# A change to a kernel

A Trainium2 kernel in Tile. Each change is traced through the code before it is run; then its result is given, and at the end why.

## The reference

~~~python
import jax, jax.numpy as jnp
from jax import lax
import numpy as np
D_MODEL = 1024
BATCH = 1
SEQ = 1024
DEPTH = 1
N_HEADS = 8
HEAD_DIM = 64
ATTN_WIDTH = N_HEADS * HEAD_DIM
N_IDX_HEADS = 8
IDX_DIM = 64
TOPK_MAX = 256
Q_BLOCK = 128
CONV_CH = 512
CONV_KERNEL = 31
D_FF = -(-8 * D_MODEL // (3 * 256)) * 256
PLE_DIM = 256
EPS = 1e-6
IN_SIZES = (ATTN_WIDTH, ATTN_WIDTH, ATTN_WIDTH, N_IDX_HEADS * IDX_DIM, IDX_DIM,
            N_IDX_HEADS, 2 * CONV_CH, D_MODEL, D_MODEL)
IN_WIDTH = sum(IN_SIZES)
kernel_name = "hybrid_dsa_conformer_gated_block"
def _split_points():
    pts, acc = [], 0
    for s in IN_SIZES[:-1]:
        acc += s
        pts.append(acc)
    return pts
def rms_norm(x, g):
    xf = x.astype(jnp.float32)
    y = xf * lax.rsqrt(jnp.mean(xf * xf, axis=-1, keepdims=True) + EPS)
    return (y * g.astype(jnp.float32)).astype(x.dtype)
def layer_norm(x, g, b):
    xf = x.astype(jnp.float32)
    mu = jnp.mean(xf, axis=-1, keepdims=True)
    var = jnp.mean(jnp.square(xf - mu), axis=-1, keepdims=True)
    y = (xf - mu) * lax.rsqrt(var + EPS)
    return (y * g.astype(jnp.float32) + b.astype(jnp.float32)).astype(x.dtype)
def dsa_attention(q, k, v, qi, ki, wi, topk):
    B, S, H, D = q.shape
    nb = S // Q_BLOCK
    key_pos = jnp.arange(S)
    q = q * (D ** -0.5)
    wi = wi * (N_IDX_HEADS ** -0.5)
    def block(n):
        t0 = n * Q_BLOCK
        qb = lax.dynamic_slice_in_dim(q, t0, Q_BLOCK, axis=1)
        qib = lax.dynamic_slice_in_dim(qi, t0, Q_BLOCK, axis=1)
        wib = lax.dynamic_slice_in_dim(wi, t0, Q_BLOCK, axis=1)
        qpos = t0 + jnp.arange(Q_BLOCK)
        causal = key_pos[None, :] <= qpos[:, None]
        rel = jax.nn.relu(jnp.einsum('bqhd,bsd->bqhs', qib, ki).astype(jnp.float32)
                          * (IDX_DIM ** -0.5))
        score = jnp.einsum('bqhs,bqh->bqs', rel, wib.astype(jnp.float32))
        score = jnp.where(causal[None], score, -jnp.inf)
        _, idx = lax.top_k(score, topk)
        ksel = jax.vmap(lambda kb, ib: kb[ib])(k, idx)
        vsel = jax.vmap(lambda vb, ib: vb[ib])(v, idx)
        logits = jnp.einsum('bqhd,bqkhd->bqhk', qb, ksel).astype(jnp.float32)
        valid = idx <= qpos[None, :, None]
        logits = jnp.where(valid[:, :, None, :], logits, -jnp.inf)
        probs = jax.nn.softmax(logits, axis=-1).astype(v.dtype)
        return jnp.einsum('bqhk,bqkhd->bqhd', probs, vsel)
    out = lax.map(block, jnp.arange(nb))
    return out.transpose(1, 0, 2, 3, 4).reshape(B, S, H * D)
def conformer_conv(u, conv_w, conv_b, ln_g, ln_b):
    a, g = jnp.split(u, 2, axis=-1)
    glu = a * jax.nn.sigmoid(g)
    y = lax.conv_general_dilated(
        glu, conv_w.astype(glu.dtype), window_strides=(1,),
        padding=[(CONV_KERNEL - 1, 0)],
        dimension_numbers=('NWC', 'WIO', 'NWC'),
        feature_group_count=CONV_CH)
    y = y + conv_b
    y = layer_norm(y, ln_g, ln_b)
    return jax.nn.silu(y)
def setup_inputs(seed: int = 0) -> dict:
    key = jax.random.key(seed)
    ks = jax.random.split(key, 24)
    f32 = jnp.float32
    def nrm(k, shape, fan_in):
        return jax.random.normal(k, shape, f32) * (fan_in ** -0.5)
    def gain(k, shape):
        return 1.0 + 0.01 * jax.random.normal(k, shape, f32)
    L = DEPTH
    return {
        "x": jax.random.normal(ks[0], (BATCH, SEQ, D_MODEL), f32),
        "p": jax.random.normal(ks[1], (DEPTH, BATCH, SEQ, PLE_DIM), f32),
        "g_mix": gain(ks[2], (L, D_MODEL)),
        "w_in": nrm(ks[3], (L, D_MODEL, IN_WIDTH), D_MODEL),
        "g_q": gain(ks[4], (L, HEAD_DIM)),
        "g_k": gain(ks[5], (L, HEAD_DIM)),
        "conv_w": nrm(ks[6], (L, CONV_KERNEL, 1, CONV_CH), CONV_KERNEL),
        "conv_b": 0.01 * jax.random.normal(ks[7], (L, CONV_CH), f32),
        "conv_ln_g": gain(ks[8], (L, CONV_CH)),
        "conv_ln_b": 0.01 * jax.random.normal(ks[9], (L, CONV_CH), f32),
        "w_attn_o": nrm(ks[10], (L, ATTN_WIDTH, D_MODEL), ATTN_WIDTH),
        "w_conv_o": nrm(ks[11], (L, CONV_CH, D_MODEL), CONV_CH),
        "w_out": nrm(ks[12], (L, D_MODEL, D_MODEL), D_MODEL),
        "g_ffn": gain(ks[13], (L, D_MODEL)),
        "w_ffn_gate": nrm(ks[14], (L, D_MODEL, D_FF), D_MODEL),
        "w_ffn_up": nrm(ks[15], (L, D_MODEL, D_FF), D_MODEL),
        "w_ffn_down": nrm(ks[16], (L, D_FF, D_MODEL), D_FF),
        "g_ple": gain(ks[17], (L, D_MODEL)),
        "w_ple_gate": nrm(ks[18], (L, D_MODEL, D_MODEL), D_MODEL),
        "w_ple_proj": nrm(ks[19], (L, PLE_DIM, D_MODEL), PLE_DIM),
    }
def reference(x, p, g_mix, w_in, g_q, g_k, conv_w, conv_b, conv_ln_g, conv_ln_b,
              w_attn_o, w_conv_o, w_out, g_ffn, w_ffn_gate, w_ffn_up, w_ffn_down,
              g_ple, w_ple_gate, w_ple_proj):
    B, S, _ = x.shape
    topk = min(TOPK_MAX, S // 4)
    pts = _split_points()
    for i in range(DEPTH):
        h = rms_norm(x, g_mix[i])
        proj = h @ w_in[i]
        q, k, v, qi, ki, wi, conv_in, gate_a, gate_c = jnp.split(proj, pts, axis=-1)
        q = rms_norm(q.reshape(B, S, N_HEADS, HEAD_DIM), g_q[i])
        k = rms_norm(k.reshape(B, S, N_HEADS, HEAD_DIM), g_k[i])
        v = v.reshape(B, S, N_HEADS, HEAD_DIM)
        qi = qi.reshape(B, S, N_IDX_HEADS, IDX_DIM)
        attn = dsa_attention(q, k, v, qi, ki, wi, topk)
        conv = conformer_conv(conv_in, conv_w[i], conv_b[i],
                              conv_ln_g[i], conv_ln_b[i])
        merged = (jax.nn.sigmoid(gate_a) * (attn @ w_attn_o[i])
                  + jax.nn.sigmoid(gate_c) * (conv @ w_conv_o[i]))
        x = x + merged @ w_out[i]
        hf = rms_norm(x, g_ffn[i])
        x = x + (jax.nn.silu(hf @ w_ffn_gate[i]) * (hf @ w_ffn_up[i])) @ w_ffn_down[i]
        hp = rms_norm(x, g_ple[i])
        x = x + jax.nn.sigmoid(hp @ w_ple_gate[i]) * (p[i] @ w_ple_proj[i])
    return x
_first_inputs = setup_inputs
def setup_inputs(seed=0):
    import zlib
    import numpy as np
    out = dict(_first_inputs(seed))
    spreads = {}
    factors = {}
    for name, (base, spread) in spreads.items():
        noise = np.random.default_rng([zlib.crc32(name.encode()), seed]).standard_normal(out[name].shape)
        drawn = base * np.exp(spread * noise) if base else spread * noise
        out[name] = __import__('jax').numpy.asarray(drawn.astype(out[name].dtype))
    for name, factor in factors.items():
        out[name] = (out[name] * factor).astype(out[name].dtype)
    return out
_narrow_inputs = setup_inputs
def setup_inputs(seed=0):
    out = dict(_narrow_inputs(seed))
    wider = {'g_mix': 9.93,
     'g_q': 12.0,
     'g_k': 12.0,
     'conv_b': 9.81,
     'conv_ln_g': 12.0,
     'conv_ln_b': 12.0,
     'g_ffn': 9.35,
     'g_ple': 12.0}
    for name, times in wider.items():
        mean = out[name].mean()
        out[name] = (mean + times * (out[name] - mean)).astype(out[name].dtype)
    return out
_drawn_inputs = setup_inputs
def setup_inputs(seed=0):
    import zlib
    import numpy as np
    out = dict(_drawn_inputs(seed))
    spreads = {}
    factors = {'g_q': 7.135, 'g_k': 6.148, 'g_ple': 3.017}
    for name, (base, spread) in spreads.items():
        noise = np.random.default_rng([zlib.crc32(name.encode()), seed]).standard_normal(out[name].shape)
        drawn = base * np.exp(spread * noise) if base else spread * noise
        out[name] = __import__('jax').numpy.asarray(drawn.astype(out[name].dtype))
    for name, factor in factors.items():
        out[name] = (out[name] * factor).astype(out[name].dtype)
    return out
~~~

## The kernel

This version passes the check below. Parts that the changes do not touch are left out, as marked.

~~~python
from contextlib import ExitStack
import numpy as np
import concourse.bacc as bacc
import concourse.bass as bass
import concourse.tile as tile
from concourse import mybir
from concourse._compat import with_exitstack
from concourse.bass_utils import run_bass_kernel_spmd
from concourse.masks import make_identity
F32 = mybir.dt.float32
FR = mybir.dt.float32r
BF16 = mybir.dt.bfloat16
F16 = mybir.dt.float16
I32 = mybir.dt.int32
AF = mybir.ActivationFunctionType
ALU = mybir.AluOpType
PSUM = bass.MemoryType.PSUM
DRAM = bass.MemoryType.DRAM
P = 128
S = 1024
D = 1024
H = 512
NH = 8
HD = 64
CC = 512
TAPS = 31
TOPK = 256
EPS = 1e-6
BIG = 3.0e38
NEG = -1.0e30
PSCALE = 4096.0
UNITS = 38
WBUFS = 3
RAWS = 2
SQ_N = (2, 2, 2, 2, 0, 0, 0, 0)
IX1 = (0, 0, 1, 1, 1, 1, 1, 1)
IXT = (0, 2, 2, 2, 2, 2, 3, 3)
MIX = 'iitci' * 8
C_T1, C_T2, C_C = (2, 2, 2), (0, 1, 1), (0, 4, 4)
G_C = (3, 4) * 8
K_T1, K_T2, K_C, K_D = (3, 50, 50, 50), (1, 1, 2, 50), (3, 3, 3, 3), (5, 5, 5, 5)
V_C, V_D, V_NORM = (3, 4, 4, 60), (4, 6, 6, 60), (0, 0, 0, 1)
FILL = (2, 2, 2, 2, 2, 1, 1, 1)
CHUNKS = ((0, 1), (2, 3, 4, 5), (6, 7, 8, 9), (10, 11, 12, 13), (14, 15, 16, 17), (18, 19, 20, 21))
DOWN = [0, 2, 6, 10, 14, 18]
V_MIX, V_FFN, V_PLE = 0, 8, 16
V_GQ, V_GK = 24, 25
V_CB, V_LG, V_LB = 26, 30, 34
V_CW = 38
V_N = 38 + 4 * TAPS
@with_exitstack
def tile_layer(ctx: ExitStack, tc: tile.TileContext, A, out):
    nc = tc.nc
    pe, dve, act, pool, sp = nc.tensor, nc.vector, nc.scalar, nc.gpsimd, nc.sync
    cp = ctx.enter_context(tc.tile_pool(name="const", bufs=1))
    up = ctx.enter_context(tc.tile_pool(name="units", bufs=UNITS))
    wp = ctx.enter_context(tc.tile_pool(name="weights", bufs=WBUFS))
    gp = ctx.enter_context(tc.tile_pool(name="psg", bufs=2, space=PSUM))
    mp = ctx.enter_context(tc.tile_pool(name="psm", bufs=3, space=PSUM))
    fp = ctx.enter_context(tc.tile_pool(name="psf", bufs=1, space=PSUM))
    dp = ctx.enter_context(tc.tile_pool(name="spill", bufs=1, space=DRAM))
    cnt = [0]
    def nm(s):
        cnt[0] += 1
        return f"{s}_{cnt[0]}"
    def U(name="u", dt=F32, shape=(P, S)):
        return up.tile(list(shape), dt, tag="u", name=nm(name))
    def C(shape, dt=F32, name="c"):
        n = nm(name)
        return cp.tile(list(shape), dt, tag=n, name=n)
    def PG():
        return gp.tile([P, S], F32, tag="g", name=nm("g"))
    def PM(shape=(P, 512)):
        return mp.tile(list(shape), F32, tag="m", name=nm("m"))
# ... lines 75 to 77 left out
    ones = C((P, 1), name="ones")
    pool.memset(ones, 1.0)
    mhalf = C((P, 64), name="mhalf")
    pool.memset(mhalf, -0.5)
    headsel = C((P, 2), name="headsel")
    pool.memset(headsel, 0.0)
    for u in range(2):
        pool.memset(headsel[64 * u:64 * u + 64, u:u + 1], 1.0)
    def pump(gen, k=1):
        for _ in range(k):
            next(gen, None)
    def chain(*gens):
        for g in gens:
            yield from g
    def mv(dst, src):
        sp.dma_start(dst.bitcast(F32), src.bitcast(F32))
    def vec(c):
        return vecs[:, c:c + 1]
    def load_w(src):
        n = src.shape[-1]
        raw = wp.tile([P, S], F32, tag="raw", name=nm("raw"), bufs=RAWS)[:, :n]
        sp.dma_start(raw, src)
        return raw
    def split_w(raw, lo_eng):
        n = raw.shape[-1]
        hi = wp.tile([P, S], FR, tag="whi", name=nm("whi"))[:, :n]
        lo = wp.tile([P, S], FR, tag="wlo", name=nm("wlo"))[:, :n]
        act.activation(hi, raw, AF.Copy)
        lo_eng.tensor_tensor(lo, raw, hi.bitcast(F32), op=ALU.subtract)
        return hi, lo
    HV = [slice(0, 512), slice(512, 1024)]
    plan, loaded, made = [], [], []
    def want(name, i=None, eng=None):
        plan.append((name, i, eng or pool))
    def load(n):
        while len(loaded) < min(n, len(plan)):
            n_, i_, _ = plan[len(loaded)]
            loaded.append(load_w(A[n_] if i_ is None else A[n_][i_]))
    def stage(n):
        while len(made) < min(n, len(plan)):
            load(len(made) + 1)
            made.append(split_w(loaded[len(made)], plan[len(made)][2]))
    def weights(name, i=None, ahead=2):
        at_ = weights.at
        assert plan[at_][:2] == (name, i), (plan[at_], name, i)
        stage(at_ + ahead)
        load(at_ + ahead + 1)
        weights.at += 1
        t = made[at_]
        made[at_] = None
        return t
    weights.at = 0
    def split_x(hi, lo, x, lo_eng=None):
        act.activation(hi, x, AF.Copy)
        (lo_eng or dve).tensor_tensor(lo, x, hi.bitcast(F32), op=ALU.subtract)
    def gemm(groups, W, X, k0=0, k1=None, fill=None, per=()):
        K = len(W)
        for k in range(k0, K if k1 is None else k1):
            if fill is not None:
                pump(fill, per[k])
            for t, (wi, xi) in enumerate(((0, 0), (0, 1), (1, 0))):
                for ps, sl in groups:
                    pe.matmul(ps, lhsT=W[k][wi], rhs=X[k][xi][:, sl],
                              start=(k == 0 and t == 0), stop=(k == K - 1 and t == 2))
    def halves(ps):
        return [(ps[:, 0:512], slice(0, 512)), (ps[:, 512:1024], slice(512, 1024))]
    def wk(wt, K, off=0, width=P, stride=P):
        return [(wt[0][:, off + k * stride: off + k * stride + width],
                 wt[1][:, off + k * stride: off + k * stride + width]) for k in range(K)]
    def rstd_of(sumsq_ps, scale, width):
        ms = up.tile([P, 64], F32, tag="s64", name=nm("ms"), bufs=4)[:, :width]
        dve.tensor_scalar(ms, sumsq_ps, scale, EPS, op0=ALU.mult, op1=ALU.add)
        r = up.tile([P, 64], F32, tag="s64", name=nm("r"), bufs=4)[:, :width]
        pool.tensor_tensor(r, ms, mhalf[:, :width], op=ALU.pow)
        return r
    def colsum(x, tbs):
        ps = PM()
        for i, tb in enumerate(tbs):
            pe.matmul(ps[:, i:i + 1], lhsT=x[:, tb * P:(tb + 1) * P], rhs=ones,
                      start=True, stop=True)
        return ps[:, :len(tbs)]
    def replicate(r, n):
        reps = []
        for h in range(0, n, 4):
            ps = PM()
            for i in range(4):
                pe.transpose(ps[:, i * P:(i + 1) * P], r[:, h + i:h + i + 1].to_broadcast([P, P]), ident)
            reps.append(ps)
        return reps
    def accum_sq(ss, x, sl):
        sq = U("sq")
        act.activation(sq[:, sl], x[:, sl], AF.Square)
        if ss[0] is None:
            ss[0] = sq
        else:
            dve.tensor_tensor(ss[0][:, sl], ss[0][:, sl], sq[:, sl], op=ALU.add)
    def rms_stats(acc, hs):
        tbs = list(range(hs[0] * 4, hs[-1] * 4 + 4))
        return rstd_of(colsum(acc, tbs), 1.0 / D, len(tbs))
    def rms_apply(xs, gcol, hs, HI, LO, r):
        sl = slice(hs[0] * 512, hs[-1] * 512 + 512)
        rep = replicate(r, 4 * len(hs))
        h, prev = None, None
        for k in range(len(xs) + 1):
            if k < len(xs):
                h = U("h")
                for r_, hf in zip(rep, hs):
                    s_ = HV[hf]
                    dve.scalar_tensor_tensor(h[:, s_], xs[k][:, s_], vec(gcol + k), r_, op0=ALU.mult, op1=ALU.mult)
            if prev is not None:
                split_x(HI[k - 1][:, sl], LO[k - 1][:, sl], prev[:, sl], pool if k % 2 else dve)
            prev = h
            yield
    for i in range(2):
        want("w_pp", i, pool if i else dve)
    want("w_kiwi")
    for i in range(4):
        want("w_qi", i)
    for i in range(4):
        want("w_ca", i)
        want("w_cg", i)
    for n in range(8):
        want("w_ga", n)
        want("w_gc", n)
    for name in ("w_k", "w_v", "w_q", "w_co", "w_ao"):
        for i in range(4):
            want(name, i, dve if name in ("w_q", "w_v") else pool)
    for i in range(16):
        want("w_out", i % 8, dve)
    for ci, fs in enumerate(CHUNKS):
        for f in fs * (2 if ci == 0 else 1):
            want("w_fg", f, dve)
            want("w_fu", f, dve)
        for i in list(range(len(fs))) * (2 if ci == len(CHUNKS) - 1 else 1):
            want("w_fd", DOWN[ci] + i, dve)
    for i in range(16):
        want("w_pg", i % 8, dve)
    xs = []
    spill_pw = []
# ... lines 217 to 222 left out
    def x_loads(n):
        for _ in range(n):
            t = U("x")
            sp.dma_start(t, A["xT"][len(xs)])
            xs.append(t)
    def pw_block(n, pT, then):
        ps = PG()
        wt = wk(ppw[n // 4], 2, off=(n % 4) * 256)
        if n:
            gemm(halves(ps), wt, pT)
        else:
            for h in halves(ps):
                gemm([h], wt, pT)
        then()
        o = U("pw")
        if n in (1, 3):
            dve.tensor_copy(o, ps)
        else:
            act.activation(o, ps, AF.Copy)
        d = dp.tile([P, S], F32, tag=f"pw{n}", name=nm("pw"))
        sp.dma_start(d, o)
        spill_pw.append(d)
    def start():
        pin = [[U("p")[:, 0:512] for _ in range(2)] for _ in HV]
        ws = [slice(0, 256), slice(256, 1024)]
        raws = [U("pw"), wp.tile([P, S], F32, tag="raw", name=nm("raw"), bufs=RAWS)]
        for i in range(2):
            sp.dma_start(pin[i][0], A["pT"][0][:, HV[i]])
            sp.dma_start(raws[i][:, ws[i]], A["w_pp"][0][:, ws[i]])
            sp.dma_start(pin[i][1], A["pT"][1][:, HV[i]])
        loaded.append(None)
        x_loads(4)
        load(2)
# ... lines 256 to 258 left out
        whi, wlo = (wp.tile([P, S], FR, tag=t, name=nm(t)) for t in ("whi", "wlo"))
        made.append((whi, wlo))
        pT = [(U("phi", FR), U("plo", FR)) for _ in range(2)]
        for i, sl in enumerate(HV):
            split_x(whi[:, ws[i]], wlo[:, ws[i]], raws[i][:, ws[i]])
            for k in range(2):
                split_x(pT[k][0][:, sl], pT[k][1][:, sl], pin[i][k], pool if i else dve)
        ppw.append(weights("w_pp", 0, 1))
        acc = [None]
        sqs = list(xs)
        def between(n):
            if n == 2:
                stage(2)
            for _ in range(SQ_N[n]):
                accum_sq(acc, sqs.pop(0), slice(0, S))
        for n in range(8):
            if n == 4:
                ppw.append(weights("w_pp", 1, 1))
            pw_block(n, pT, lambda: between(n))
            if n == 4:
                r0 = rms_stats(acc[0], (0, 1))
                dve.tensor_tensor(gqk, vec(V_GQ), vec(V_GK), op=ALU.mult)
            if n == 5:
                stage(3)
# ... lines 283 to 288 left out
            if n >= 5:
                pump(ap_)
        return ap_
    kih = U("kih", FR)
    kil = U("kil", FR)
    wiT = U("wiT")
    def first_blocks(ap_):
# ... lines 296 to 301 left out
        for k in range(8):
            if k == 5:
                stage(5)
                load(6)
            pump(ap_, 1 if k < 7 else 9)
            if k < 5:
                gemm(gk, wk_, hT, k, k + 1)
                gemm(qi_groups(pq), wk(wq, 8), hT, k, k + 1)
        gemm(gk, wk_, hT, 5)
        act.activation(kih[0:64], ps[0:64], AF.Copy)
        dve.tensor_tensor(kil[0:64], ps[0:64], kih[0:64].bitcast(F32), op=ALU.subtract)
        mv(kih[64:128], kih[0:64])
# ... lines 314 to 317 left out
    def qi_groups(ps):
        return [(ps[:, 0, 0:384], slice(256, 640)), (ps[:, 1, 0:384], slice(640, 1024))]
    def qi_out(j, ps):
        hi, lo = U("qih", FR), U("qil", FR)
        hv = hi[:, 0:768].rearrange("p (a b) -> p a b", a=2)
        lv = lo[:, 0:768].rearrange("p (a b) -> p a b", a=2)
        act.activation(hv, ps[:, :, 0:384], AF.Copy)
        dve.tensor_tensor(lv, ps[:, :, 0:384], hv.bitcast(F32), op=ALU.subtract)
        for u in range(2):
            q = qis[2 * j + u]
            rows = slice(64 * u, 64 * u + 64)
            mv(q[0:64, 0:768], hi[rows, 0:768])
            mv(q[64:128, 0:768], lo[rows, 0:768])
    keep = C((P, P), name="keep")
    pool.memset(keep, BIG)
    pool.affine_select(out=keep, in_=keep, pattern=[[-1, P]], compare_op=ALU.is_ge,
                       fill=-BIG, base=0, channel_multiplier=1)
    bias = {b: C((P, P * (b + 1)), BF16, name="bias") for b in range(8)}
    for b in range(2):
        pool.memset(bias[b], 0.0)
        blk = bias[b][:, P * b: P * b + P]
        pool.affine_select(out=blk, in_=blk, pattern=[[-1, P]], compare_op=ALU.is_ge,
                           fill=NEG, base=0, channel_multiplier=1)
    YB = list(range(2, 8))
    yt = {}
    for bs in ((7,), (6,), (5,), (4, 2), (3,)):
        t = U("Y")
        at_ = 0
        for b in bs:
            yt[b] = t[:, at_:at_ + P * (b + 1)]
            at_ += P * (b + 1)
    def ysl(b):
        return yt[b]
    def spans(n):
        n = max(n, 256)
        return (1, n) if n <= 512 else (2, n // 2)
    def view(ps, n):
        a, w = spans(n)
        return ps.rearrange("p (a b) -> p a b", a=2)[:, 0:a, 0:w]
    def idx_head(b, h):
        n = P * (b + 1)
        a, w = spans(n)
        for i in range(a):
            ks = slice(i * w, (i + 1) * w)
            ps = PM()[:, :w]
            for t, kk in enumerate((kih, kil)):
                pe.matmul(ps, lhsT=qis[h][:, P * b - 256: P * b - 128], rhs=kk[:, ks], start=(t == 0), stop=(t == 1))
            y = ysl(b)[:, ks]
            rel = U("rel")[:, :w]
            act.activation(rel, ps, AF.Relu, scale=HD ** -0.5)
            if h == 0:
                dve.tensor_scalar(y, rel, wi[:, b, 0:1], None, op0=ALU.mult)
            else:
                dve.scalar_tensor_tensor(y, rel, wi[:, b, h:h + 1], y, op0=ALU.mult, op1=ALU.add)
        if h == NH - 1:
            d = ysl(b)[:, P * b:]
            dve.tensor_tensor(d, d, keep, op=ALU.min)
    def idx_scores(bs, hs):
        for h in hs:
            for b in bs:
                idx_head(b, h)
                yield
    ix1 = [idx_scores((7, 6, 5), (2 * j, 2 * j + 1)) for j in range(4)]
    ix2 = idx_scores((4, 3, 2), range(NH))
    qis = [U("qis", FR) for _ in range(NH)]
    def qi_block(j):
        wt = weights("w_qi", j)
        ps = PG().rearrange("p (a b) -> p a b", a=2)
        gemm(qi_groups(ps), wk(wt, 8), hT, fill=ix1[j - 2] if j > 1 else None, per=IX1)
        if j == 1:
            pw = PM()
            for tb in range(8):
                pe.transpose(pw[:, tb * 8:tb * 8 + 8], wiT[0:8, tb * P:(tb + 1) * P], ident[0:8, 0:8])
            dve.tensor_scalar(wi.rearrange("p a b -> p (a b)"), pw[:, 0:64], float(NH) ** -0.5, None, op0=ALU.mult)
        qi_out(j, ps)
    junk = C((P, S), BF16, name="junk")
    gteq = C((P, 2 * S), BF16, name="gteq")
    def topk(YB):
        nb = len(YB)
        cn = C((P, nb), name="cn")
        sg = C((P, nb), name="sg")
        kk = C((P, nb), name="kk")
        nv = C((P, nb), name="nv")
        cur = C((P, nb), name="cur")
        tr = C((P, nb), name="tr")
        tk = C((P, nb), name="tk")
        for i, b in enumerate(YB):
            pool.memset(nv[:, i:i + 1], float(P * (b + 1) - 2 * TOPK + 1))
        pool.memset(cur, 0.0)
        for i, b in enumerate(YB):
            dve.tensor_scalar(junk[:, :P * (b + 1)], ysl(b), 0.0, 0.0, op0=ALU.is_ge, op1=ALU.add,
                              accum_out=cn[:, i:i + 1])
        dve.tensor_scalar(tr, cn, float(TOPK), None, op0=ALU.is_ge)
        dve.tensor_scalar(sg, tr, 2.0, -1.0, op0=ALU.mult, op1=ALU.add)
        dve.tensor_tensor(kk, tr, nv, op=ALU.mult)
        dve.tensor_scalar(kk, kk, float(TOPK), None, op0=ALU.add)
        for i, b in enumerate(YB):
            dve.tensor_scalar(ysl(b), ysl(b), sg[:, i:i + 1], None, op0=ALU.mult)
        yield
        for bit in range(30, -1, -1):
            dve.tensor_scalar(tr.bitcast(I32), cur.bitcast(I32), 1 << bit, None, op0=ALU.bitwise_or)
            for i, b in enumerate(YB):
                dve.tensor_scalar(junk[:, :P * (b + 1)], ysl(b), tr[:, i:i + 1], 0.0, op0=ALU.is_lt, op1=ALU.add,
                                  accum_out=cn[:, i:i + 1])
            dve.tensor_tensor(tk, cn, kk, op=ALU.is_lt)
            dve.tensor_tensor(tk, tk, tr, op=ALU.mult)
            dve.tensor_tensor(cur, cur, tk, op=ALU.max)
            yield
        dve.tensor_tensor(cur, cur, sg, op=ALU.mult)
        for i, b in enumerate(YB):
            n = P * (b + 1)
            dve.tensor_scalar(ysl(b), ysl(b), sg[:, i:i + 1], None, op0=ALU.mult)
            gt, eq = gteq[:, :n], gteq[:, S:S + n]
            dve.tensor_scalar(gt, ysl(b), cur[:, i:i + 1], 0.0, op0=ALU.is_gt, op1=ALU.add,
                              accum_out=cn[:, i:i + 1])
            dve.tensor_scalar(kk[:, i:i + 1], cn[:, i:i + 1], -1.0, float(TOPK), op0=ALU.mult, op1=ALU.add)
            dve.tensor_scalar(eq, ysl(b), cur[:, i:i + 1], None, op0=ALU.is_equal)
            pre = junk.bitcast(F16)[:, :n]
            dve.tensor_tensor_scan(pre, eq, eq, 0.0, op0=ALU.add, op1=ALU.bypass)
            dve.scalar_tensor_tensor(eq, pre, kk[:, i:i + 1], eq, op0=ALU.is_le, op1=ALU.mult)
            dve.scalar_tensor_tensor(eq, eq, -1.0, gt, op0=ALU.add, op1=ALU.add)
            dve.tensor_scalar(bias[b], eq, -NEG, None, op0=ALU.mult)
            yield
    glu = []
    cain = {}
    def conv_a(j, fill=None, per=()):
        wa = weights("w_ca", j)
        ps = PG()
        gemm(halves(ps), wk(wa, 8), hT, fill=fill, per=per)
        a = U("ca")
        act.activation(a, ps, AF.Copy)
        cain[j] = a
    def conv_g(j, fill=None, per=()):
        wg = weights("w_cg", j)
        ps = PG()
        gemm(halves(ps), wk(wg, 8), hT, fill=fill, per=per)
        s = U("cs")
        act.activation(s, ps, AF.Sigmoid)
        g = U("glu")
        pool.tensor_tensor(g, cain.pop(j), s, op=ALU.mult)
        glu.append(g)
    cacc = {}
    def tap(j, i):
        sh = TAPS - 1 - i
        return glu[j][:, :S - sh], slice(sh, S), vec(V_CW + j * TAPS + i)
    def conv_taps(j, taps):
        acc = U("cacc")
        cacc[j] = acc
        act.activation(acc, glu[j], AF.Identity, scale=tap(j, TAPS - 1)[2], bias=vec(V_CB + j))
        for i in taps:
            g, sl, w = tap(j, i)
            pr = U("cp")
            act.activation(pr[:, sl], g, AF.Copy, scale=w)
            pool.tensor_tensor(acc[:, sl], acc[:, sl], pr[:, sl], op=ALU.add)
            yield
    def conv_norm():
        ys = [cacc[j] for j in range(4)]
        t1, t2 = U("t1"), U("t2")
        dve.tensor_tensor(t1, ys[0], ys[1], op=ALU.add)
        dve.tensor_tensor(t2, ys[2], ys[3], op=ALU.add)
        dve.tensor_tensor(t1, t1, t2, op=ALU.add)
        yield
        cs = colsum(t1, range(8))
        mu = up.tile([P, 64], F32, tag="s64", name=nm("mu"), bufs=4)[:, :8]
        dve.tensor_scalar(mu, cs, 1.0 / CC, None, op0=ALU.mult)
        yield
        rep = replicate(mu, 8)
        acc = [None]
        for j in range(4):
            for sl, r_ in zip(HV, rep):
                dve.tensor_tensor(ys[j][:, sl], ys[j][:, sl], r_, op=ALU.subtract)
            accum_sq(acc, ys[j], slice(0, S))
        yield
        r = rstd_of(colsum(acc[0], range(8)), 1.0 / CC, 8)
        yield
        rep = replicate(r, 8)
        for j in range(4):
            for sl, r_ in zip(HV, rep):
                dve.tensor_tensor(ys[j][:, sl], ys[j][:, sl], r_, op=ALU.mult)
        for j in range(4):
            act.activation(ys[j], ys[j], AF.Silu, scale=vec(V_LG + j), bias=vec(V_LB + j))
            hi, lo = U("chi", FR), U("clo", FR)
            dve.tensor_copy(hi, ys[j])
            pool.tensor_tensor(lo, ys[j], hi.bitcast(F32), op=ALU.subtract)
            cT.append((hi, lo))
    cT = []
    VW = 2 + 3 * HD
    vall = []
    def v_block(j):
        wt = weights("w_v", j)
        ps = PG()
        gemm(halves(ps), wk(wt, 8), hT)
        vt = U("vt")
        act.activation(vt, ps, AF.Copy)
        return vt
    def v_turn(j, vt):
        pt = PG()
        for tb in range(8):
            pe.transpose(pt[:, tb * P:(tb + 1) * P], vt[:, tb * P:(tb + 1) * P], ident)
        pv = pt.rearrange("p (t h c) -> p t h c", t=8, h=2)
        r = U("vr")
        rv = r.rearrange("p (t h c) -> p t h c", t=8, h=2)
        for u in range(2):
            vv = U("vall", BF16, (P, 8, VW))
            pool.memset(vv[:, :, 0:2], 1.0)
            parts = [vv[:, :, 2 + 64 * i: 66 + 64 * i] for i in range(3)]
            act.activation(parts[0], pv[:, :, u], AF.Copy)
            dve.tensor_tensor(rv[:, :, u], pv[:, :, u], parts[0], op=ALU.subtract)
            act.activation(parts[1], rv[:, :, u], AF.Copy)
            dve.tensor_tensor(parts[2], rv[:, :, u], parts[1], op=ALU.subtract)
            vall.append(vv)
    spill_g = {}
    def gate_block(which, n):
        wt = weights("w_gc" if which else "w_ga", n)
        ps = PG()
        gemm(halves(ps), wk(wt, 8), hT)
        s = U("sg")
        act.activation(s, ps, AF.Sigmoid)
        d = dp.tile([P, S], F32, tag=f"sg{which}{n}", name=nm("sgd"))
        sp.dma_start(d, s)
        spill_g[which, n] = d
    qd, kd = [], []
    def to_dram(hi, lo, dst, name):
        ds = []
        for t, part in ((hi, "h"), (lo, "l")):
            tag = nm(name + part)
            d = dp.tile([P, S], FR, tag=tag, name=tag)
            mv(d, t)
            ds.append(d)
        dst.append(ds)
    rq, nrq = [], []
    def qk_gemm(which, j):
        wt = weights("w_k" if which else "w_q", j)
        ps = PG()
        gemm(halves(ps), wk(wt, 8), hT)
        sq = U("sq")
        act.activation(sq, ps, AF.Square)
        if which:
            o = U("k")
            act.activation(o, ps, AF.Copy, scale=gqk)
            return sq, o
        hi, lo = U("qh", FR), U("ql", FR)
        split_x(hi, lo, ps)
        to_dram(hi, lo, qd, "qd")
        return sq, None
    def qk_stats(sq):
        st = PM()
        for tb in range(8):
            pe.matmul(st[:, 2 * tb:2 * tb + 2], lhsT=sq[:, tb * P:(tb + 1) * P], rhs=headsel, start=True, stop=True)
        return rstd_of(st[:, 0:16], 1.0 / HD, 16)
    def q_scales(r):
        for dst, sign in ((rq, 1.0), (nrq, -1.0)):
            t = up.tile([P, 16], F32, tag="rq", name=nm("rq"), bufs=8)
            dve.tensor_scalar(t, r, sign * HD ** -0.5, None, op0=ALU.mult)
            dst.append(t)
    def k_stats(sq, o):
        r = qk_stats(sq)
        rb = U("rb")
        act.activation(rb.rearrange("p (t h c) -> p t h c", t=8, h=2),
                       r.rearrange("p (t h) -> p t h", t=8).unsqueeze(3).to_broadcast([P, 8, 2, HD]), AF.Copy)
        return o, rb
    def k_norm(o, rb):
        for hf, sl in enumerate(HV):
            rp = PM()
            for tb in range(4):
                c = hf * 512 + tb * P
                pe.transpose(rp[:, tb * P:(tb + 1) * P], rb[:, c:c + P], ident)
            dve.tensor_tensor(o[:, sl], o[:, sl], rp, op=ALU.mult)
        hi, lo = U("kh", FR), U("kl", FR)
        split_x(hi, lo, o)
        to_dram(hi, lo, kd, "kd")
    aT = []
    stk = {}
    def att_prep(j):
        (qh, ql), (kh, kl) = qd[j], kd[j]
        for u in range(2):
            rows = slice(64 * u, 64 * u + 64)
            a, b0, b1 = U("qst", FR), U("kst", FR), U("kst", FR)
            mv(a[0:64], qh[rows])
            mv(a[64:128], ql[rows])
            for o in (0, 64):
                mv(b0[o:o + 64], kh[rows])
                mv(b1[o:o + 64], kl[rows])
            stk[2 * j + u] = a, b0, b1
    avs = {}
    class Unit:
        def __init__(self, j, b):
            self.j, self.b, self.n = j, b, P * (b + 1)
            self.a, self.w = spans(self.n)
            self.mx = up.tile([P, 2], F32, tag="s2", name=nm("mx"), bufs=12)
            self.nmx = up.tile([P, 2], F32, tag="s2", name=nm("nmx"), bufs=12)
            self.lg, self.pt, self.o = [None, None], [None, None], None
# ... lines 610 to 624 left out
        def negmax(self):
            dve.tensor_tensor(self.nmx, self.mx, nrq[self.j][:, 2 * self.b:2 * self.b + 2], op=ALU.mult)
        def exp(self, u):
            h = 2 * self.b + u
            lg = self.lg[u][:, :self.n]
            act.activation(lg, lg, AF.Exp, scale=rq[self.j][:, h:h + 1], bias=self.nmx[:, u:u + 1])
# ... lines 631 to 644 left out
        def values(self, u):
            if u == 0:
                self.o = PM()
            hi, lo = self.pt[u]
            oo = self.o[:, u * VW:(u + 1) * VW]
            for kb in range(self.b + 1):
                vv = vall[2 * self.j + u][:, kb]
                pe.matmul(oo, lhsT=hi[:, kb * P:(kb + 1) * P], rhs=vv, start=(kb == 0), stop=False)
                pe.matmul(oo[:, 0:130], lhsT=lo[:, kb * P:(kb + 1) * P], rhs=vv[:, 0:130],
                          start=False, stop=(kb == self.b))
            self.pt[u] = None
        def finish(self):
# ... lines 657 to 661 left out
            rc = up.tile([P, 2], F32, tag="s2", name=nm("rc"), bufs=12)
            dve.reciprocal(rc, o2[:, :, 0])
            sm = up.tile([P, 2, 3, HD], F32, tag="osum", name=nm("osum"), bufs=2)
            for u in range(2):
                act.activation(sm[:, u], o2[:, u, 2:VW].rearrange("p (i c) -> p i c", i=3), AF.Copy,
                               scale=rc[:, u:u + 1])
            pool.tensor_tensor(sm[:, :, 1], sm[:, :, 1], sm[:, :, 2], op=ALU.add)
            pool.tensor_tensor(avv[:, self.b], sm[:, :, 0], sm[:, :, 1], op=ALU.add)
    def att_turn(j, half):
        av = avs[j]
        if len(aT) == j:
            aT.append((U("ahi", FR), U("alo", FR)))
        ps = PM()
        for i in range(4):
            c = half * 512 + i * P
            pe.transpose(ps[:, i * P:(i + 1) * P], av[:, c:c + P], ident)
        return j, half, ps
    def att_split(j, half, ps):
        hi, lo = (t[:, HV[half]] for t in aT[j])
        dve.tensor_copy(hi, ps)
        dve.tensor_tensor(lo, ps, hi.bitcast(F32), op=ALU.subtract)
    spill_c = {}
    def co_blocks():
        def fetch(n):
            g = U("scl")
            sp.dma_start(g, spill_g[1, n])
            return g
        nxt = fetch(0)
        for n2 in range(4):
            wt = weights("w_co", n2)
            for i in range(2):
                n = 2 * n2 + i
                g = nxt
                d = dp.tile([P, S], F32, tag=f"cg{n}", name=nm("cgd"))
                for sl in HV:
                    ps = fp.tile([P, 512], F32, tag="f", name=nm("f"))
                    for k in range(4):
                        gemm([(ps, sl)], wk(wt, 4, off=512 * i), cT, k, k + 1)
                        if k == 3:
                            dve.tensor_tensor(g[:, sl], g[:, sl], ps, op=ALU.mult)
                        if sl == HV[1] and k == 0 and n < 7:
                            nxt = fetch(n + 1)
                        yield
                sp.dma_start(d, g)
                spill_c[n] = d
    ct = chain(*(conv_taps(j, range(TAPS - 1)) for j in range(3)))
    def conv_rest():
        acc = cacc[3] = U("cacc")
        act.activation(acc, glu[3], AF.Identity, scale=tap(3, TAPS - 1)[2], bias=vec(V_CB + 3))
        for i in range(TAPS - 1):
            g, sl, w = tap(3, i)
            dve.scalar_tensor_tensor(acc[:, sl], g, w, acc[:, sl], op0=ALU.mult, op1=ALU.add)
            yield
    cd = conv_rest()
    cn_ = conv_norm()
    t1 = topk([7, 6, 5])
    t2 = topk([4, 3, 2])
    def mixed():
        for c in MIX:
            pump({"i": ix2, "t": t1, "c": ct}[c])
            yield
    ixt = mixed()
    with tc.manual_schedule():
        first_blocks(start())
        for j in range(1, 4):
            qi_block(j)
        conv_a(0, ix1[2], IX1)
        conv_g(0, ix1[3], IX1)
        for n, f in ((1, conv_a), (2, conv_g), (3, conv_a)):
            f((n + 1) // 2, ixt, IXT)
        pump(ixt, 60)
    for n, f in enumerate((conv_g, conv_a, conv_g)):
        f((n + 1) // 2 + 2)
        pump(t1, C_T1[n])
        pump(t2, C_T2[n])
        pump(ct, C_C[n])
    for n in range(16):
        gate_block(n % 2, n // 2)
        pump(t1, 2)
        pump(t2, 2)
        pump(ct, G_C[n])
    xk, rk = {}, {}
    def k_step(i):
        if i in xk:
            rk[i] = k_stats(*xk.pop(i))
        if i - 1 in rk:
            k_norm(*rk.pop(i - 1))
    for i in range(4):
        xk[i] = qk_gemm(1, i)
        pump(t1, K_T1[i])
        k_step(i - 1)
        pump(t2, K_T2[i])
        pump(ct, K_C[i])
        pump(cd, K_D[i])
    vt = {}
    for i in range(4):
        vt[i] = v_block(i)
        k_step(3 + i)
        if i:
            v_turn(i - 1, vt.pop(i - 1))
        pump(ct, V_C[i])
        pump(cd, V_D[i])
        pump(cn_, V_NORM[i])
    xq = {}
    for i in range(4):
        xq[i] = qk_gemm(0, i)
        if i == 0:
            pump(cn_)
            v_turn(3, vt.pop(3))
        else:
            q_scales(qk_stats(xq.pop(i - 1)[0]))
        if i == 2:
            att_prep(0)
        pump(cn_)
    co = co_blocks()
    todo = [(j, b) for j in range(4) for b in (range(7, -1, -1) if j % 2 == 0 else range(8))]
    N = len(todo)
    un = {}
    with tc.manual_schedule():
        for i in range(-2, N + 1):
            new, nxt, cur, old = None, un.get(i + 1), un.get(i), un.pop(i - 1, None)
            if i + 2 < N:
                new = un[i + 2] = Unit(*todo[i + 2])
# ... lines 785 to 788 left out
            if i % 8 == 2 and i < 24:
                att_prep(i // 8 + 1)
            fill = FILL[cur.b] if 0 <= i < N else 0
            for u in range(2):
                if new:
                    new.scores(u)
                if u < fill:
                    pump(co)
                if 0 <= i < N:
                    cur.turn(u)
                if old:
                    old.values(u)
                if nxt:
                    nxt.exp(u)
                if u + 2 < fill:
                    pump(co)
            if new:
                new.negmax()
            if old:
                old.finish()
            if i > 4 and i % 4 == 1:
                j, odd = (i - 5) // 8, (i - 5) % 8 // 4
                att_split(*att_turn(j, (1 - odd) if j % 2 == 0 else odd))
    pump(co, 64)
    att_split(*att_turn(3, 1))
    mhi, mlo, sg_, cg_ = [], [], {}, {}
    def merge_load(n):
        sg_[n], cg_[n] = U("sal"), U("cgl")
        sp.dma_start(sg_[n], spill_g[0, n])
        sp.dma_start(cg_[n], spill_c[n])
    for n in range(2):
        merge_load(n)
    for n2 in range(4):
        wt = weights("w_ao", n2)
        for i in range(2):
            n = 2 * n2 + i
# ... lines 825 to 843 left out
    class Norm:
        def __init__(self, gcol, HI, LO):
            self.gcol, self.HI, self.LO = gcol, HI, LO
            self.acc, self.r = [None], None
        def square(self, n, sl):
            accum_sq(self.acc, x2[n], sl)
        def stats(self, hf):
            self.r = rms_stats(self.acc[0], (hf,))
        def apply(self, hf):
            pump(rms_apply(x2, self.gcol, (hf,), self.HI, self.LO, self.r), 99)
    nf = [Norm(V_FFN, fhi, flo) for _ in range(2)]
    for hf in range(2):
        for n in range(8):
# ... lines 857 to 863 left out
            if hf and n == 1:
                nf[0].apply(0)
    def gate_up(f, hs, hi, lo, then=(), eng=None):
        sl = slice(hs[0] * 512, hs[-1] * 512 + 512)
        pss = []
# ... lines 869 to 916 left out
        sl = HV[hf]
# ... lines 918 to 936 left out
def _blocks(w, cols):
    K, N = w.shape
    w = w.reshape(K // P, P, N // cols, cols)
    return np.ascontiguousarray(w.transpose(2, 1, 0, 3)).reshape(N // cols, P, (K // P) * cols)
def _pairs(b, m):
    n = b.shape[0]
    return np.ascontiguousarray(b.reshape(n // m, m, P, -1).transpose(0, 2, 1, 3)).reshape(n // m, P, -1)
# ... lines 944 to 967 left out
    def cols(v):
        return v.reshape(-1, P).T
# ... lines 970 to 977 left out
def kernel(**inputs):
    nc = bacc.Bacc("TRN2", target_bir_lowering=False, num_devices=1)
    arr = arrays(inputs)
    aps = {k: nc.dram_tensor(k, v.shape, mybir.dt.from_np(v.dtype), kind="ExternalInput").ap() for k, v in arr.items()}
    out = nc.dram_tensor("out_0_dram", (8, P, S), F32, kind="ExternalOutput").ap()
    with tile.TileContext(nc, schedule_with_timeline_sim=True) as tc:
        tile_layer(tc, aps, out)
    r = run_bass_kernel_spmd(nc, [arr], core_ids=[0])
    o = r.results[0]["out_0_dram"]
    return np.ascontiguousarray(o.reshape(D, S).T).reshape(1, S, D)
~~~

## The check

Each version is built for the chip and then run in the instruction-level simulator with its race detector on. The run must end, and the outputs must be finite and agree with the reference within bounds. A version can fail by a data race, a semaphore race, a deadlock, NaN or inf, wrong values, a read of memory that it has not written, or a refusal by the build. The simulator fills memory that was never written with NaN and refuses most reads of bytes that still belong to an earlier tile. Tile gives a tile its slot at its first write; tiles of one tag take their slots in the order in which the code first writes them, while other ready work may be reordered; a deadlock over slots is found when the kernel is built.

## Change 1, to the kernel above

~~~diff
--- before.py
+++ after.py
@@ -28,18 +28,19 @@
 EPS = 1e-6
 BIG = 3.0e38
 NEG = -1.0e30
+FMAX = float(np.finfo(np.float32).max)
 PSCALE = 4096.0
-UNITS = 38
+UNITS = 37
 WBUFS = 3
 RAWS = 2
 SQ_N = (2, 2, 2, 2, 0, 0, 0, 0)
 IX1 = (0, 0, 1, 1, 1, 1, 1, 1)
 IXT = (0, 2, 2, 2, 2, 2, 3, 3)
 MIX = 'iitci' * 8
-C_T1, C_T2, C_C = (2, 2, 2), (0, 1, 1), (0, 4, 4)
-G_C = (3, 4) * 8
-K_T1, K_T2, K_C, K_D = (3, 50, 50, 50), (1, 1, 2, 50), (3, 3, 3, 3), (5, 5, 5, 5)
-V_C, V_D, V_NORM = (3, 4, 4, 60), (4, 6, 6, 60), (0, 0, 0, 1)
+T_C, C_C = (8, 8, 8), (4, 5, 5)
+T_G, G_C = 8, (4,) * 16
+T_K, K_C = 20, (5, 5, 5, 5)
+V_C, V_NORM = (8, 50, 50, 50), (0, 0, 0, 1)
 FILL = (2, 2, 2, 2, 2, 1, 1, 1)
 CHUNKS = ((0, 1), (2, 3, 4, 5), (6, 7, 8, 9), (10, 11, 12, 13), (14, 15, 16, 17), (18, 19, 20, 21))
 DOWN = [0, 2, 6, 10, 14, 18]
@@ -108,7 +109,7 @@
     HV = [slice(0, 512), slice(512, 1024)]
     plan, loaded, made = [], [], []
     def want(name, i=None, eng=None):
-        plan.append((name, i, eng or pool))
+        plan.append((name, i, eng or dve))
     def load(n):
         while len(loaded) < min(n, len(plan)):
             n_, i_, _ = plan[len(loaded)]
@@ -189,7 +190,7 @@
             prev = h
             yield
     for i in range(2):
-        want("w_pp", i, pool if i else dve)
+        want("w_pp", i)
     want("w_kiwi")
     for i in range(4):
         want("w_qi", i)
@@ -201,7 +202,7 @@
         want("w_gc", n)
     for name in ("w_k", "w_v", "w_q", "w_co", "w_ao"):
         for i in range(4):
-            want(name, i, dve if name in ("w_q", "w_v") else pool)
+            want(name, i, pool if name in ("w_co", "w_ao") else dve)
     for i in range(16):
         want("w_out", i % 8, dve)
     for ci, fs in enumerate(CHUNKS):
@@ -391,52 +392,64 @@
             dve.tensor_scalar(wi.rearrange("p a b -> p (a b)"), pw[:, 0:64], float(NH) ** -0.5, None, op0=ALU.mult)
         qi_out(j, ps)
     junk = C((P, S), BF16, name="junk")
+    junka = C((P, S), BF16, name="junka")
     gteq = C((P, 2 * S), BF16, name="gteq")
-    def topk(YB):
-        nb = len(YB)
-        cn = C((P, nb), name="cn")
-        sg = C((P, nb), name="sg")
-        kk = C((P, nb), name="kk")
-        nv = C((P, nb), name="nv")
-        cur = C((P, nb), name="cur")
-        tr = C((P, nb), name="tr")
-        tk = C((P, nb), name="tk")
-        for i, b in enumerate(YB):
-            pool.memset(nv[:, i:i + 1], float(P * (b + 1) - 2 * TOPK + 1))
-        pool.memset(cur, 0.0)
-        for i, b in enumerate(YB):
-            dve.tensor_scalar(junk[:, :P * (b + 1)], ysl(b), 0.0, 0.0, op0=ALU.is_ge, op1=ALU.add,
-                              accum_out=cn[:, i:i + 1])
-        dve.tensor_scalar(tr, cn, float(TOPK), None, op0=ALU.is_ge)
-        dve.tensor_scalar(sg, tr, 2.0, -1.0, op0=ALU.mult, op1=ALU.add)
-        dve.tensor_tensor(kk, tr, nv, op=ALU.mult)
-        dve.tensor_scalar(kk, kk, float(TOPK), None, op0=ALU.add)
-        for i, b in enumerate(YB):
-            dve.tensor_scalar(ysl(b), ysl(b), sg[:, i:i + 1], None, op0=ALU.mult)
-        yield
-        for bit in range(30, -1, -1):
-            dve.tensor_scalar(tr.bitcast(I32), cur.bitcast(I32), 1 << bit, None, op0=ALU.bitwise_or)
-            for i, b in enumerate(YB):
-                dve.tensor_scalar(junk[:, :P * (b + 1)], ysl(b), tr[:, i:i + 1], 0.0, op0=ALU.is_lt, op1=ALU.add,
-                                  accum_out=cn[:, i:i + 1])
-            dve.tensor_tensor(tk, cn, kk, op=ALU.is_lt)
-            dve.tensor_tensor(tk, tk, tr, op=ALU.mult)
-            dve.tensor_tensor(cur, cur, tk, op=ALU.max)
-            yield
-        dve.tensor_tensor(cur, cur, sg, op=ALU.mult)
-        for i, b in enumerate(YB):
-            n = P * (b + 1)
-            dve.tensor_scalar(ysl(b), ysl(b), sg[:, i:i + 1], None, op0=ALU.mult)
+    class Search:
+        def __init__(self, b):
+            self.b, self.n = b, P * (b + 1)
+            self.cn, self.sg, self.k2, self.kk, self.cur, self.tr, self.tk, self.base = (
+                C((P, 1), name=n) for n in ("cn", "sg", "k2", "kk", "cur", "tr", "tk", "base"))
+            pool.memset(self.cur, 0.0)
+        def signs(self):
+            y, n = ysl(self.b), self.n
+            dve.tensor_scalar(junk[:, :n], y, 0.0, 0.0, op0=ALU.is_ge, op1=ALU.add, accum_out=self.cn)
+            dve.tensor_scalar(self.tr, self.cn, float(TOPK), None, op0=ALU.is_ge)
+            dve.tensor_scalar(self.sg, self.tr, 2.0, -1.0, op0=ALU.mult, op1=ALU.add)
+            dve.tensor_scalar(y, y, self.sg, None, op0=ALU.mult)
+            dve.tensor_scalar(self.kk, self.tr, float(n - 2 * TOPK + 1), float(TOPK), op0=ALU.mult, op1=ALU.add)
+            dve.tensor_scalar(self.k2, self.kk, 2.0, float(-2 - n), op0=ALU.mult, op1=ALU.add)
+        def bit(self, i):
+            if i == 0:
+                pool.memset(self.tr, 2.0 ** -126)
+            elif i <= 8:
+                pool.tensor_scalar(self.tr, self.cur, 2.0 ** (128 >> (i - 1)), FMAX, op0=ALU.mult, op1=ALU.min)
+            else:
+                if i == 9:
+                    pool.tensor_copy(self.base, self.cur)
+                pool.tensor_scalar(self.tr, self.base, 2.0 ** (8 - i), self.cur, op0=ALU.mult, op1=ALU.add)
+            act.activation(junka[:, :self.n], ysl(self.b), AF.Sign, scale=-1.0, bias=self.tr, accum_out=self.cn)
+            pool.tensor_scalar(self.tk, self.cn, self.k2, self.tr, op0=ALU.is_le, op1=ALU.mult)
+            pool.tensor_scalar(self.cur, self.cur, self.tk, None, op0=ALU.max)
+        def settle(self):
+            dve.tensor_scalar(junk[:, :self.n], ysl(self.b), self.cur, 0.0, op0=ALU.is_le, op1=ALU.add,
+                              accum_out=self.cn)
+            dve.tensor_scalar(self.tk, self.cn, self.kk, 0.75 * 2.0 ** -23, op0=ALU.is_lt, op1=ALU.mult)
+            dve.scalar_tensor_tensor(self.cur, self.cur, self.tk, self.cur, op0=ALU.mult, op1=ALU.add)
+            dve.tensor_scalar(self.cur, self.cur, self.sg, None, op0=ALU.mult)
+        def mask(self):
+            b, n = self.b, self.n
+            dve.tensor_scalar(ysl(b), ysl(b), self.sg, None, op0=ALU.mult)
             gt, eq = gteq[:, :n], gteq[:, S:S + n]
-            dve.tensor_scalar(gt, ysl(b), cur[:, i:i + 1], 0.0, op0=ALU.is_gt, op1=ALU.add,
-                              accum_out=cn[:, i:i + 1])
-            dve.tensor_scalar(kk[:, i:i + 1], cn[:, i:i + 1], -1.0, float(TOPK), op0=ALU.mult, op1=ALU.add)
-            dve.tensor_scalar(eq, ysl(b), cur[:, i:i + 1], None, op0=ALU.is_equal)
+            dve.tensor_scalar(gt, ysl(b), self.cur, 0.0, op0=ALU.is_gt, op1=ALU.add, accum_out=self.cn)
+            dve.tensor_scalar(self.kk, self.cn, -1.0, float(TOPK), op0=ALU.mult, op1=ALU.add)
+            dve.tensor_scalar(eq, ysl(b), self.cur, None, op0=ALU.is_equal)
             pre = junk.bitcast(F16)[:, :n]
             dve.tensor_tensor_scan(pre, eq, eq, 0.0, op0=ALU.add, op1=ALU.bypass)
-            dve.scalar_tensor_tensor(eq, pre, kk[:, i:i + 1], eq, op0=ALU.is_le, op1=ALU.mult)
+            dve.scalar_tensor_tensor(eq, pre, self.kk, eq, op0=ALU.is_le, op1=ALU.mult)
             dve.scalar_tensor_tensor(eq, eq, -1.0, gt, op0=ALU.add, op1=ALU.add)
             dve.tensor_scalar(bias[b], eq, -NEG, None, op0=ALU.mult)
+    def searches(bs):
+        ss = [Search(b) for b in bs]
+        for s in ss:
+            s.signs()
+            yield
+        for i in range(32):
+            for s in ss:
+                s.bit(i)
+                yield
+        for s in ss:
+            s.settle()
+            s.mask()
             yield
     glu = []
     cain = {}
@@ -466,9 +479,7 @@
         act.activation(acc, glu[j], AF.Identity, scale=tap(j, TAPS - 1)[2], bias=vec(V_CB + j))
         for i in taps:
             g, sl, w = tap(j, i)
-            pr = U("cp")
-            act.activation(pr[:, sl], g, AF.Copy, scale=w)
-            pool.tensor_tensor(acc[:, sl], acc[:, sl], pr[:, sl], op=ALU.add)
+            dve.scalar_tensor_tensor(acc[:, sl], g, w, acc[:, sl], op0=ALU.mult, op1=ALU.add)
             yield
     def conv_norm():
         ys = [cacc[j] for j in range(4)]
@@ -704,18 +715,15 @@
                         yield
                 sp.dma_start(d, g)
                 spill_c[n] = d
-    ct = chain(*(conv_taps(j, range(TAPS - 1)) for j in range(3)))
-    def conv_rest():
-        acc = cacc[3] = U("cacc")
-        act.activation(acc, glu[3], AF.Identity, scale=tap(3, TAPS - 1)[2], bias=vec(V_CB + 3))
-        for i in range(TAPS - 1):
-            g, sl, w = tap(3, i)
-            dve.scalar_tensor_tensor(acc[:, sl], g, w, acc[:, sl], op0=ALU.mult, op1=ALU.add)
-            yield
-    cd = conv_rest()
+    ct = chain(*(conv_taps(j, range(TAPS - 1)) for j in range(4)))
     cn_ = conv_norm()
-    t1 = topk([7, 6, 5])
-    t2 = topk([4, 3, 2])
+    t1, t2 = searches((7, 6, 5)), searches((4, 3, 2))
+    def both():
+        while True:
+            for t in (t1, t2):
+                next(t, None)
+                yield
+    tk_ = both()
     def mixed():
         for c in MIX:
             pump({"i": ix2, "t": t1, "c": ct}[c])
@@ -732,13 +740,11 @@
         pump(ixt, 60)
     for n, f in enumerate((conv_g, conv_a, conv_g)):
         f((n + 1) // 2 + 2)
-        pump(t1, C_T1[n])
-        pump(t2, C_T2[n])
+        pump(tk_, T_C[n])
         pump(ct, C_C[n])
     for n in range(16):
         gate_block(n % 2, n // 2)
-        pump(t1, 2)
-        pump(t2, 2)
+        pump(tk_, T_G)
         pump(ct, G_C[n])
     xk, rk = {}, {}
     def k_step(i):
@@ -748,11 +754,9 @@
             k_norm(*rk.pop(i - 1))
     for i in range(4):
         xk[i] = qk_gemm(1, i)
-        pump(t1, K_T1[i])
+        pump(tk_, T_K)
         k_step(i - 1)
-        pump(t2, K_T2[i])
         pump(ct, K_C[i])
-        pump(cd, K_D[i])
     vt = {}
     for i in range(4):
         vt[i] = v_block(i)
@@ -760,7 +764,6 @@
         if i:
             v_turn(i - 1, vt.pop(i - 1))
         pump(ct, V_C[i])
-        pump(cd, V_D[i])
         pump(cn_, V_NORM[i])
     xq = {}
     for i in range(4):
~~~

### Trace

1. Hunks in order.
 - Constants: `FMAX` is new, `UNITS` goes from 38 to 37 (tag "u"), and the pump counts change.
 - `want` defaults to `dve`, and the `w_pp` and w_k/w_v/w_q/w_co/w_ao splits change engine.
 - `topk` becomes `Search` and `searches`. It adds `junka` (128x1024 BF16) and eight `[P,1]` constants per block. The count moves to a ScalarE Sign with `accum_out`, and the update moves to GpSimd.
 - `conv_taps` loses `pr` and becomes one VectorE operation per tap.
 - `conv_rest` goes, and `ct` now covers j=0..3.
 - `t1` and `t2` are interleaved by `both()`, and the pump loops are edited.

2. Weight splits. `lo_eng.tensor_tensor(lo, raw, hi.bitcast(F32), ...)` reads SBUF only, so either engine is legal. Tile orders the reads after `act.activation(hi, raw, AF.Copy)`. Closed.

3. Space. One unit of 4096 bytes is returned. `junka` takes 2048 bytes. The old searches held 14 small constants and the new ones hold 48. At 32 bytes each that adds 34 x 32 = 1088. Growth is 3136 bytes against 4096 returned, so the pool total falls.

4. Slots in the first manual section, at `conv_g(1, ixt)`, with all eight qis counted as if still live: hT 16, kih/kil 2, qis 8, Y 5, glu 2, ca 1, cs 1, cacc 1, rel 1. That is 37. The removed `pr` would make it 38, so even this high count fits. In attention the live set depends on `scores`, `turn` and `finish`, which are partly left out, so no count can be formed there.

5. Does every generator finish before its consumer? `searches` yields 3 + 32*3 + 3 = 102 times. `t1` receives 8 from `MIX`. `tk_` receives 24 + 128 + 80 = 232, or 116 for each of `t1` and `t2`. Both complete in the K loop, before attention reads `bias`.
 `ct` has 4*30 = 120 yields: 8 + 14 + 64 + 20 = 106 before the V loop, then 8, then 50. It ends at i=1, and `cn_` starts at i=3. `glu[3]` exists by the third conv call, well before tap 90. Closed by these counts.

6. Conv arithmetic. `dve.scalar_tensor_tensor(acc[:, sl], g, w, acc[:, sl], ...)` has the same shapes as the old `conv_rest`. `acc` is first written in full by the Identity activation. In-place access has equal indices for input and output. Closed.

7. Search condition. Let L, E and G be the counts of y below, equal to and above `tr`. The Sign sum is L-G = 2L+E-n. With `k2` = 2kk-2-n, acceptance means L+E/2 <= kk-1. The old test was L < kk.
 A single equal element is therefore rejected, leaving the predecessor. `settle` detects #(y <= cur) < kk and adds 0.75*2^-23 of `cur`, which is between 0.75 and 1.5 ulp and rounds to one ulp. With E=2 and L=kk-2 the value itself is accepted and `settle` adds nothing. The correction holds for normal numbers.

8. Later bits by hand. At i=2 the factor is 2^64, and at i=8 it is 2^1. At i=9 `base` is copied and `tr = base*2^-1 + cur`. At i=31 the factor is 2^-23. The scalars `self.cur`, `self.k2` and `self.tr` are `[P,1]` fp32 in SBUF, written before use: `pool.memset(self.cur, 0.0)`, `signs`, and the preceding line. GpSimd touches no PSUM here.

9. First trips. i=0: `tr` = 2^-126, and `cur` becomes 2^-126 or stays 0. i=1: 128 >> 0 = 128, so the line is `pool.tensor_scalar(self.tr, self.cur, 2.0 ** 128, FMAX, op0=ALU.mult, op1=ALU.min)`.
 Is 2^128 a usable immediate? The Trainium skill (DVE scalar operands) states that an instruction immediate is fp32. The largest fp32 is 2^128 - 2^104, so the immediate becomes inf. That page concerns VectorE; for GpSimd the skill does not state the immediate's width, though the operand tiles are fp32.

10. Case `cur` = 2^-126: the product is inf and the min gives FMAX. The Sign count then finds every y below and rejects it. The 128 step of the exponent is lost, so the search tops out below 2^2. Scores are a sum of eight relu terms times weights over sqrt(8), with spread near 0.7, so thresholds of 4 or more look unlikely. This case survives.

11. Case `cur` = 0. Can it occur? It needs a threshold below 2^-126, in practice exactly 0. A key whose eight products are all non-positive scores exactly 0, about one key in 256. For b=3 that is roughly two keys of 512.
 The threshold is 0 when #pos < 256 <= #pos + #zero. #pos varies widely from row to row with the signs of `wi`. Over the 768 searched rows a few such rows are expected. There `sg` = 1, kk = n-255, and #(y < 2^-126) = n-#pos >= kk, so i=0 rejects and `cur` stays 0.

12. For those rows i=1 computes 0 * inf = NaN, then min(NaN, FMAX). If min drops the NaN, `tr` = FMAX, the test rejects, `cur` stays 0 and the mask is right. If min passes the NaN, `bias=self.tr` makes the Sign input NaN, `tk` = 0*NaN = NaN, and the max may take it into `cur`. `gt` and `eq` are then all zero, and the row's mask is -1e30 everywhere. The skill does not say which min applies.

13. Race check on the new chain. GpSimd writes `tr`, ScalarE reads it and writes `cn`, and GpSimd reads `cn`. All are Tile tiles, so semaphores are generated. `junka` is written only by ScalarE and never read. Consecutive GpSimd operations keep the same partitions, hence the same cores.

14. Weighing. The counts, space and tie correction close. The slot margin in attention stays uncounted. The place met first is i=1 of `bit`: an immediate beyond fp32 multiplied by a zero `cur`, in rows whose threshold is exactly zero. The forecast is a NaN on the way, softened by the chance that min absorbs it or that the immediate is held wider.

Verdict before the run: it produces NaN or inf (chance of passing: 48 in 100).

### Result

The version produced NaN or inf.

~~~text
NonfiniteError: dt.float32@Y_36_131_set:[[1024, 128], [1, 1024]]_scaled_and_biased has 6494 nonfinite elements, 4.95452880859375%
~~~

## Trying a fix

The array is the 128x1024 scores of block 7 after scale and bias: the input to Sign in `bit`. Its 6494 nonfinite elements are not a multiple of 1024, so whole NaN rows cannot explain them all. At i=1, `2.0 ** 128` exceeds fp32; `cur` = 2^-126 times inf is cut to `FMAX`, about 3.4e38. `keep` put -`BIG` in the 8128 future positions. Where `sg` = 1, `scale=-1.0, bias=self.tr` forms 3e38 + 3.4e38, which overflows. Rows with `sg` = -1 stay finite. The `FMAX` line of the change set this off. Zero `cur` times inf is a second slip there. One cure is to keep the factor finite and small enough to leave `tr` low. Capping it at 2^127 cures both; later factors are already small.

~~~diff
--- before.py
+++ after.py
@@ -413,5 +413,5 @@
                 pool.memset(self.tr, 2.0 ** -126)
             elif i <= 8:
-                pool.tensor_scalar(self.tr, self.cur, 2.0 ** (128 >> (i - 1)), FMAX, op0=ALU.mult, op1=ALU.min)
+                pool.tensor_scalar(self.tr, self.cur, 2.0 ** min(128 >> (i - 1), 127), FMAX, op0=ALU.mult, op1=ALU.min)
             else:
                 if i == 9:
~~~

The i=1 trial becomes 2 or 0, so adding 3e38 stays finite. Exponent steps 127, 64, 32, 16, 8, 4, 2, 1 still reach every offset up to 254, so no binade is skipped. A zero `cur` keeps a zero trial and stays zero. No tile or count changes. What remains is a later fault hidden by this one: a race in the left-out attention lines or a wrong tie. The tie arithmetic holds by recount, so a pass is likely. Chance of passing: 86 in 100.

The patched version passed the check.

The run confirms that the patched version ends with finite outputs within bounds; it was not run on a chip. It does not show whether rows with a zero `cur` occurred, or how an inf product would have behaved there. The patch cures the fault and gives up nothing of the change. `FMAX` stays as the cap: a sum could overflow again only after the search had accepted 2^121, far above these scores.

## Why change 1 failed

The rule is that a Sign of a difference can be relied on to replace a comparison only while the difference stays within fp32. It combines the code with the skill pages: fp32 immediates (stated for VectorE) and an fp32 affine before the lookup. The old search used `is_lt` and never added `tr` to a score, so the masking values could not overflow.

On a chip. ScalarE would also form inf and return the function's special result. Sign's is not printed; if it is 1, the count is unchanged, so harm on a chip is unclear.

The trace in hindsight. The outcome was reached by a wrong cause. Steps 9 and 10 came nearest: the immediate becomes inf, and the min gives `FMAX`. Step 10 is false: "This case survives" checks only the count, and not the sum that ScalarE forms before it takes Sign. Step 14 is false in naming "a zero `cur`" as the condition: with `cur` = 2^-126 the sum overflows too, in any `sg` = +1 row with masked keys. Its softening by a min that absorbs the NaN fails as well: that leaves `FMAX` as the trial, and the same sum overflows. The result makes an inf immediate on GpSimd likely: a wide 2^128 would give 4. The NaN of step 12 is neither shown nor ruled out by the failing run; the patched version removes it, since zero times a finite factor is zero. Step 1 is false in part: of w_k, w_v, w_q, w_co and w_ao only w_k changes engine, and of the two `w_pp` splits only the second; this did not bear on the result. Step 4 formed no count for attention, whose lines are partly left out; slots did not fail.

To carry over. When a comparison becomes a Sign of a difference, add the largest trial value to the largest masking sentinel and check that the sum stays within fp32.
